# A change to a kernel

A Trainium2 kernel in Tile. Each change is traced through the code before it is run; then its result is given, and at the end why.

## The inputs

From the reference program:

~~~python
D_MODEL = 1024
BATCH = 1
SEQ = 1024
DEPTH = 2
HEAD_DIM = 64
ROPE_THETA = 10000.0
EPS = 1e-6
N_MIXERS = 2
DIL_GROUPS = ((128, 1), (512, 4), (2048, 16))
N_DIL_GROUPS = len(DIL_GROUPS)
DIL_HEADS = D_MODEL // HEAD_DIM
DIL_WIDTH = DIL_HEADS * HEAD_DIM
DIL_IN = 3 * N_DIL_GROUPS * DIL_WIDTH + DIL_WIDTH
DIFF_HEADS = D_MODEL // HEAD_DIM // 2
DIFF_QK_DIM = HEAD_DIM
DIFF_V_DIM = 2 * HEAD_DIM
DIFF_WIDTH = DIFF_HEADS * DIFF_V_DIM
DIFF_QK_WIDTH = 2 * DIFF_HEADS * DIFF_QK_DIM
DIFF_IN = 2 * DIFF_QK_WIDTH + 2 * DIFF_WIDTH
Q_BLOCK = 128
N_DIL_LAYERS = (DEPTH + 1) // 2
N_DIFF_LAYERS = DEPTH // 2
kernel_name = "hybrid_dilated_diff_attention_trunk"
_drawn_inputs = setup_inputs
def setup_inputs(seed: int = 0) -> dict:
    key = jax.random.key(seed)
    ks = jax.random.split(key, 12)
    f32 = jnp.float32
    x = jax.random.normal(ks[0], (BATCH, SEQ, D_MODEL), f32)
    norm_pre = 1.0 + 0.05 * jax.random.normal(ks[1], (DEPTH, D_MODEL), f32)
    norm_post = 1.0 + 0.05 * jax.random.normal(ks[2], (DEPTH, D_MODEL), f32)
    dil_w_in = jax.random.normal(ks[3], (N_DIL_LAYERS, D_MODEL, DIL_IN), f32) * D_MODEL ** -0.5
    dil_w_out = jax.random.normal(ks[4], (N_DIL_LAYERS, DIL_WIDTH, D_MODEL), f32) * DIL_WIDTH ** -0.5
    diff_w_in = jax.random.normal(ks[5], (N_DIFF_LAYERS, D_MODEL, DIFF_IN), f32) * D_MODEL ** -0.5
    diff_w_out = jax.random.normal(ks[6], (N_DIFF_LAYERS, DIFF_WIDTH, D_MODEL), f32) * DIFF_WIDTH ** -0.5
    diff_lambda_q1 = 0.1 * jax.random.normal(ks[7], (N_DIFF_LAYERS, DIFF_QK_DIM), f32)
    diff_lambda_k1 = 0.1 * jax.random.normal(ks[8], (N_DIFF_LAYERS, DIFF_QK_DIM), f32)
    diff_lambda_q2 = 0.1 * jax.random.normal(ks[9], (N_DIFF_LAYERS, DIFF_QK_DIM), f32)
    diff_lambda_k2 = 0.1 * jax.random.normal(ks[10], (N_DIFF_LAYERS, DIFF_QK_DIM), f32)
    diff_subln = 1.0 + 0.05 * jax.random.normal(ks[11], (N_DIFF_LAYERS, DIFF_V_DIM), f32)
    return {"x": x, "norm_pre": norm_pre, "norm_post": norm_post,
            "dil_w_in": dil_w_in, "dil_w_out": dil_w_out,
            "diff_w_in": diff_w_in, "diff_w_out": diff_w_out,
            "diff_lambda_q1": diff_lambda_q1, "diff_lambda_k1": diff_lambda_k1,
            "diff_lambda_q2": diff_lambda_q2, "diff_lambda_k2": diff_lambda_k2,
            "diff_subln": diff_subln}
def setup_inputs(seed=0):
    import zlib
    import numpy as np
    out = dict(_drawn_inputs(seed))
    spreads = {}
    factors = {'diff_lambda_q2': 23.962,
     'diff_lambda_k2': 46.168,
     'diff_lambda_q1': 8.0,
     'diff_lambda_k1': 8.0}
    for name, (base, spread) in spreads.items():
        noise = np.random.default_rng([zlib.crc32(name.encode()), seed]).standard_normal(out[name].shape)
        drawn = base * np.exp(spread * noise) if base else spread * noise
        out[name] = __import__('jax').numpy.asarray(drawn.astype(out[name].dtype))
    for name, factor in factors.items():
        out[name] = (out[name] * factor).astype(out[name].dtype)
    return out
~~~

## The kernel

This version passes the check below.

~~~python
import math
from contextlib import ExitStack
import numpy as np
import concourse.bass as bass
import concourse.tile as tile
from concourse import mybir
from concourse._compat import with_exitstack
F32 = mybir.dt.float32
F32R = mybir.dt.float32r
AF = mybir.ActivationFunctionType
ALU = mybir.AluOpType
AX = mybir.AxisListType
PSUM = bass.MemoryType.PSUM
DRAM = bass.MemoryType.DRAM
P = 128
T = 1024
D = 1024
KT = D // P
NB = T // P
HD = 64
NG = 3
EPS = 1e-6
NEG = -1.0e30
QSCALE = HD ** -0.5
LAMBDA_INIT = 0.8 - 0.6 * math.exp(-0.3 * 1)
SQ_SHIFT = 2.0 ** -32
SQ_CLAMP = 2.0 ** 72
SQ_LIMIT = 2.0 ** 64
LEAD0, RATE0, LATE0 = 1.9, 2.2, 2
LEAD1, RATE1, LATE1 = 2.2, 1.05, 2
def tables():
    tok = np.arange(T)
    expo = -np.arange(0, HD, 2, dtype=np.float32) / np.float32(HD)
    freqs = np.power(np.float32(10000.0), expo).astype(np.float32)
    ang = (tok.astype(np.float32)[None, :] * freqs[:, None]).astype(np.float32)
    cos, sin = np.cos(ang).astype(np.float32), np.sin(ang).astype(np.float32)
    sc = np.float32(QSCALE)
    cos = np.stack([cos * sc, cos * sc, cos, cos], axis=1).reshape(128, T)
    sin = np.stack([sin * sc, sin * sc, sin, sin], axis=1).reshape(128, T)
    def add(ok):
        return np.where(ok, 0.0, NEG).astype(np.float32)
    p = np.arange(128)
    prev = add(p[None, :] >= p[:, None])
    cur = add(p[None, :] <= p[:, None])
    pair = add((p[None, :] <= p[:, None]) & ((p[None, :] - p[:, None]) % 2 == 0))
    zero = np.zeros((128, 512), np.float32)
    return {
        "cos": np.ascontiguousarray(cos),
        "sin": np.ascontiguousarray(sin),
        "masks": np.ascontiguousarray(np.concatenate([prev, cur, pair], axis=1)),
        "maskd": np.ascontiguousarray(np.concatenate([zero, cur], axis=1)),
        "ident": np.eye(128, dtype=np.float32),
    }
@with_exitstack
def trunk(ctx: ExitStack, tc: tile.TileContext, a: dict, out: bass.AP):
    nc = tc.nc
    ctx.enter_context(tc.manual_schedule(engines={mybir.EngineType.PE}))
    x_v = a["x"][0].rearrange("(n p) c -> n p c", p=P)
    out_v = out[0].rearrange("(n p) c -> n p c", p=P)
    dram = ctx.enter_context(tc.tile_pool(name="dram", bufs=1, space=DRAM))
    v0_d = dram.tile([NG, 16, NB, P, P], F32, name="v0_d")
    v1_d = dram.tile([8, NB, P, 2 * P], F32, name="v1_d")
    st_d = dram.tile([16, NG, 2, T], F32, name="st_d")
    wt_d = dram.tile([16, NG, T], F32, name="wt_d")
    y_d = [dram.tile([KT, P, T], F32, name=f"y_d{l}") for l in range(2)]
    sil_d = [dram.tile([KT, P, T], F32, name=f"sil_d{l}") for l in range(2)]
    qk_d = dram.tile([32, 4, 2, 32, T], F32, name="qk_d")
    h1_d = dram.tile([NB, P, D], F32, name="h1_d")
    keep = ctx.enter_context(tc.tile_pool(name="keep", bufs=1))
    wp = ctx.enter_context(tc.tile_pool(name="wp", bufs=3))
    ps = ctx.enter_context(tc.tile_pool(name="ps", bufs=2, space=PSUM))
    XH = keep.tile([P, KT, T], F32R, name="XH")
    XL = keep.tile([P, KT, T], F32R, name="XL")
    ident = keep.tile([P, P], F32, name="ident")
    nc.sync.dma_start(ident, a["ident"])
    half_neg = keep.tile([P, 4], F32, name="half_neg")
    nc.vector.memset(half_neg, -0.5)
    def low(eng, o, full, hi):
        eng.tensor_tensor(o, full, hi.bitcast(F32), ALU.subtract)
    turn = [0]
    def alt():
        turn[0] += 1
        return nc.vector if turn[0] % 2 else nc.gpsimd
    def rstd(pool, ss, scale, tag):
        v = pool.tile([P, 1], F32, tag=tag + "v", name="v")
        r = pool.tile([P, 1], F32, tag=tag + "r", name="r")
        nc.vector.tensor_scalar(v, ss, scale, EPS, ALU.mult, ALU.add)
        nc.gpsimd.tensor_tensor(r, v, half_neg[:, 0:1], ALU.pow)
        return r
    def normed(pool, rows, g_b):
        ss = pool.tile([P, 1], F32, tag="ss", name="ss")
        xn = pool.tile([P, D], F32, tag="xn", name="xn")
        nc.scalar.activation(xn, rows, AF.Square, accum_out=ss)
        r = rstd(pool, ss, 1.0 / D, "pre")
        nc.vector.scalar_tensor_tensor(xn, rows, r, g_b, ALU.mult, ALU.mult)
        return xn
    def to_xt(xn, n, tag):
        for c in range(2):
            pt = ps.tile([P, 512], F32, tag=tag, name="pt_x")
            for j in range(4):
                kt = 4 * c + j
                nc.tensor.transpose(
                    out=pt[:, ts(j)], in_=xn[:, ts(kt)], identity=ident
                )
            src = pt.rearrange("p (j q) -> p j q", j=4)
            hi = XH[:, 4 * c : 4 * c + 4, ts(n)]
            nc.scalar.copy(hi, src)
            low(nc.vector, XL[:, 4 * c : 4 * c + 4, ts(n)], src, hi)
    def exp_table():
        tc.keep_in_program_order(nc.scalar.preload_act_table_set("exp_and_others"))
    def ts(j, w=P):
        return slice(j * w, (j + 1) * w)
    def bcast_row(pool, src, tag):
        t = pool.tile([P, D], F32, tag=tag, name=tag, bufs=1)
        nc.sync.dma_start(t, src.partition_broadcast(P))
        return t
    def raw_tile(shape):
        return wp.tile(shape, F32, tag="raw", name="raw", bufs=2)
    def w_tiles(shape):
        return (
            wp.tile(shape, F32R, tag="wh", name="wh"),
            wp.tile(shape, F32R, tag="wl", name="wl"),
        )
    def split(wh, wl, raw, eng=None):
        nc.scalar.copy(wh, raw)
        low(eng or alt(), wl, raw, wh)
    def w_cols(w, c0, nc_):
        return w[:, c0 : c0 + nc_].rearrange("(k p) c -> p k c", p=P)
    def load_cols(w, c0):
        raw = raw_tile([P, KT, P])
        nc.sync.dma_start(raw, w_cols(w, c0, P))
        return raw
    def v_unit(w, c0, xh_, xl_, dst):
        parts = []
        for c in range(2):
            raw = raw_tile([P, 4, 256])
            nc.sync.dma_start(
                raw, w[4 * c * P : 4 * (c + 1) * P, c0 : c0 + 256].rearrange("(k p) c -> p k c", p=P)
            )
            wh, wl = w_tiles([P, 4, 256])
            split(wh, wl, raw, nc.vector)
            parts.append((wh, wl))
        for b2 in range(NB // 2):
            pv = ps.tile([P, 512], F32, tag="pj", name="pv")
            k = 0
            for c in range(2):
                for e in range(2):
                    o = pv[:, ts(e, 256)]
                    for j in range(4):
                        wh, wl = (t[:, j, :] for t in parts[c])
                        xh, xl = (t[:, 4 * c + j, ts(2 * b2 + e)] for t in (xh_, xl_))
                        for l, r_ in ((xh, wh), (xh, wl), (xl, wh)):
                            nc.tensor.matmul(o, lhsT=l, rhs=r_, start=k == 0, stop=k == 6 * KT - 1,
                                             skip_group_check=True)
                            k += 1
                            yield 256
            dst(b2, pv)
    written = set()
    def qk_unit(pool, unit, w, cq, ck, sub=1, on_pool=False):
        raws = [load_cols(w, cq), load_cols(w, ck)]
        tiles = []
        for half in range(2):
            wh, wl = w_tiles([P, KT, P])
            for s, raw in enumerate(raws):
                src = raw.rearrange("p k (h e f) -> p k h e f", h=2, e=2)[:, :, :, half, :]
                dh = wh.rearrange("p k (f s h) -> p k s h f", s=2, h=2)[:, :, s]
                dl = wl.rearrange("p k (f s h) -> p k s h f", s=2, h=2)[:, :, s]
                split(dh, dl, src)
            tiles.append((wh, wl))
        r = pool.tile([P, 2, T], F32, tag="r", name="r", bufs=1)
        for c in range(2):
            tok = ts(c, 512)
            pp = []
            for half in range(2):
                o = ps.tile([P, 512], F32, tag="pj", name="pqk")
                yield from project(o, *tiles[half], tok)
                pp.append(o)
            nat = (lambda t: t) if sub == 1 else (lambda t: t.rearrange("p (a r) -> p a r", r=sub))
            put = lambda t: t.rearrange("p (r c a) -> p c a r", r=sub, c=2)[:, c]
            if sub == 1:
                put = lambda t: t[:, tok]
            x, eng = pp, nc.vector
            if on_pool:
                x, eng = [pool.tile([P, 512], F32, tag="x", name="x") for _ in range(2)], nc.gpsimd
                for i in range(2):
                    nc.scalar.copy(x[i], pp[i])
            t1, t2, t3, t4 = (
                pool.tile([P, 512], F32, tag="t", name="t", bufs=3 - on_pool) if i < 2 or not on_pool
                else x[i - 2] for i in range(4))
            eng.tensor_mul(t1, x[0], cos[:, tok])
            eng.tensor_mul(t3, x[0], sin[:, tok])
            eng.tensor_mul(t2, x[1], sin[:, tok])
            nc.gpsimd.tensor_sub(put(r[:, 0, :]), nat(t1), nat(t2))
            eng.tensor_mul(t4, x[1], cos[:, tok])
            nc.gpsimd.tensor_add(put(r[:, 1, :]), nat(t4), nat(t3))
        written.add(unit)
        for e in range(2):
            nc.sync.dma_start(qk_d[unit, :, e].rearrange("s f t -> f s t"), r[:, e, :])
    def heads_in(pool, unit, h):
        stack = []
        for s in range(2):
            t = pool.tile([P, T], F32, tag="qs", name="qs")
            src = qk_d[unit, 2 * s + h].rearrange("e f t -> (e f) t")
            for i in range(2):
                nc.sync.dma_start(t[64 * i : 64 * i + 64], src)
            stack.append(t)
        qs, ks = stack
        qh, ql, ka = (pool.tile([P, T], F32R, tag=t, name=t) for t in ("qh", "ql", "ka"))
        nc.scalar.copy(qh, qs)
        nc.scalar.copy(ka, ks)
        low(nc.gpsimd, ql, qs, qh)
        low(nc.vector, ka[64:], ks[64:], ka[64:])
        return qh, ql, ka
    def project(o, wh, wl, tok):
        k = 0
        for kt in range(KT):
            for l, r_ in ((wh, XH), (wh, XL), (wl, XH)):
                nc.tensor.matmul(o, lhsT=l[:, kt, :], rhs=r_[:, kt, tok], start=k == 0, stop=k == 3 * KT - 1)
                k += 1
                yield 512
    def gate_unit(pool, layer, w, c0, f, among_exp=False):
        raw = load_cols(w, c0)
        wh, wl = w_tiles([P, KT, P])
        split(wh, wl, raw)
        for c in range(2):
            o = ps.tile([P, 512], F32, tag="pj", name="pg")
            yield from project(o, wh, wl, ts(c, 512))
            s = pool.tile([P, 512], F32, tag="sil", name="sil", bufs=1 if among_exp else 3)
            if among_exp:
                nc.scalar.activation(s, o, AF.Exp, scale=-1.0)
                nc.vector.tensor_scalar_add(s, s, 1.0)
                for j in range(2):
                    nc.vector.reciprocal(s[:, ts(j, 256)], s[:, ts(j, 256)])
                nc.vector.tensor_mul(s, s, o)
            else:
                nc.scalar.activation(s, o, AF.Silu)
            nc.sync.dma_start(sil_d[layer][f, :, ts(c, 512)], s)
        written.add(("gate", layer, f))
    def run(gen):
        for _ in gen:
            pass
    class Filler:
        def __init__(self, gen):
            self.gen, self.credit = gen, 0.0
        def __call__(self, cycles):
            self.credit += cycles
            while self.gen is not None and self.credit > 0:
                try:
                    cost = next(self.gen)
                except StopIteration:
                    self.gen = None
                    return
                if cost is None:
                    self.credit = 0.0
                    return
                self.credit -= cost
        def until(self, unit):
            while unit not in written:
                self.credit -= next(self.gen)
        def rest(self):
            if self.gen is not None:
                run(self.gen)
                self.gen = None
    stored = set()
    def put_y(layer, kt, c, y):
        tok = ts(c, 512)
        if kt == KT - 1:
            nc.scalar.copy(XH[:, kt, tok], y)
            low(nc.vector, XL[:, kt, tok], y, XH[:, kt, tok])
        else:
            nc.sync.dma_start(y_d[layer][kt, :, tok], y)
            if c:
                stored.add((layer, kt))
    def out_block(n, banks, kt, wh, wl):
        for k, (l, r_) in enumerate(((XH, wh), (XH, wl), (XL, wh))):
            for c in range(2):
                nc.tensor.matmul(
                    banks[c], lhsT=l[:, kt, ts(n)], rhs=r_[:, ts(c, 512)],
                    start=kt == 0 and k == 0, stop=kt == KT - 1 and k == 2,
                )
                yield 512
    def out_banks(n):
        return [ps.tile([P, 512], F32, tag=("pj", "s", "pt")[n % 3], name="po") for _ in range(2)]
    def out_weights(pool, w, kt):
        raw = raw_tile([P, D])
        nc.sync.dma_start(raw, w[ts(kt), :])
        if pool is None:
            wh, wl = w_tiles([P, D])
        else:
            wh, wl = (pool.tile([P, D], F32R, tag=f"{t}{kt}", name=t, bufs=1) for t in ("owh", "owl"))
        split(wh, wl, raw)
        return wh, wl
    def out_first(layer, w, banks):
        banks += out_banks(0)
        for kt in range(KT - 1):
            while (layer, kt) not in stored:
                yield None
            yr = raw_tile([P, T])
            nc.sync.dma_start(yr, y_d[layer][kt])
            split(XH[:, kt, :], XL[:, kt, :], yr)
            yield from out_block(0, banks, kt, *out_weights(None, w, kt))
    RESIDENT = 6
    def out_rest(pool, w, banks, finish):
        later, ws = [], {}
        for blocks in ((1, 2), (3, 4), (5, 6), (7,)):
            bs = {n: out_banks(n) for n in blocks}
            for kt in range(KT):
                if kt < RESIDENT and kt not in ws:
                    ws[kt] = out_weights(pool, w, kt)
                wt = ws[kt] if kt in ws else out_weights(None, w, kt)
                if blocks[0] == 1 and kt == KT - 1:
                    run(out_block(0, banks, kt, *wt))
                    later.append(finish(0, *banks))
                for n in blocks:
                    run(out_block(n, bs[n], kt, *wt))
            ready, later = later, []
            for n in blocks:
                later.append(finish(n, *bs[n]))
            if blocks == (7,):
                return ready + later
            for f in ready:
                if f is not None:
                    f()
    def post_norm(pool, p0, p1, g_b, res):
        s2 = pool.tile([P, 2], F32, tag="s2", name="s2")
        ss = pool.tile([P, 1], F32, tag="pss", name="pss")
        t = pool.tile([P, D], F32, tag="pn", name="pn")
        for c, p_ in enumerate((p0, p1)):
            nc.scalar.activation(t[:, ts(c, 512)], p_, AF.Square, accum_out=s2[:, c : c + 1])
        nc.vector.tensor_add(ss, s2[:, 0:1], s2[:, 1:2])
        r = rstd(pool, ss, 1.0 / D, "post")
        for c, p_ in enumerate((p0, p1)):
            nc.vector.scalar_tensor_tensor(
                t[:, ts(c, 512)], p_, r, g_b[:, ts(c, 512)], ALU.mult, ALU.mult
            )
        nc.gpsimd.tensor_add(t, t, res)
        return t
    w0 = a["dil_w_in"][0]
    SUB = (1, 4, 8)
    def by_residue(t, sub):
        return t.rearrange("p (a r) -> p r a", r=sub)
    with tc.tile_pool(name="v0", bufs=3) as vp:
        XBH = vp.tile([P, KT, T], F32R, name="XBH", bufs=1)
        XBL = vp.tile([P, KT, T], F32R, name="XBL", bufs=1)
        def values0(g, quads):
            xh_, xl_ = (XH, XL) if g == 0 else (XBH, XBL)
            for qd in quads:
                def dst(b2, pv, qd=qd):
                    vs = vp.tile([P, 2, 4, 2, HD], F32R, tag="v", name="vs")
                    src = pv.rearrange("p (b h f) -> p (b h) f", b=2, h=4)
                    hi = vs.rearrange("p b h e f -> p (b h) e f")
                    nc.scalar.copy(hi[:, :, 0, :], src)
                    low(nc.vector, hi[:, :, 1, :], src, hi[:, :, 0, :])
                    for e in range(2):
                        nc.sync.dma_start(
                            v0_d[g, 4 * qd : 4 * qd + 4, 2 * b2 + e].rearrange("h k c -> k h c"),
                            vs[:, e].rearrange("p h e f -> p h (e f)").bitcast(F32),
                        )
                yield from v_unit(w0, 2 * NG * D + g * D + qd * 256, xh_, xl_, dst)
        def reorder(sub):
            for kt in range(KT):
                for i, (d_, s_) in enumerate(((XBH, XH), (XBL, XL))):
                    o = d_[:, kt, :].rearrange("p (r a) -> p r a", r=sub)
                    v = by_residue(s_[:, kt, :], sub).bitcast(F32)
                    if i == 0:
                        nc.scalar.copy(o, v)
                    else:
                        alt().tensor_copy(o, v)
        with tc.tile_pool(name="start", bufs=2) as sp:
            g_b = bcast_row(sp, a["norm_pre"][0], "g_b")
            v = values0(0, (0,))
            for n in range(NB):
                xb = sp.tile([P, D], F32, tag="xb", name="xb")
                nc.sync.dma_start(xb, x_v[n])
                to_xt(normed(sp, xb, g_b), n, "pt")
                if n >= 2 and n % 2 == 0:
                    for _ in range(48):
                        next(v)
            run(v)
        run(values0(0, (1,)))
        reorder(SUB[1])
        for f in range(4):
            run(gate_unit(vp, 0, w0, 3 * NG * D + f * P, f))
        run(values0(1, range(4)))
        reorder(SUB[2])
        for f in range(4, 8 - LATE0):
            run(gate_unit(vp, 0, w0, 3 * NG * D + f * P, f))
        run(values0(0, (2, 3)))
        run(values0(2, range(4)))
    cos = keep.tile([P, T], F32, name="cos")
    sin = keep.tile([P, T], F32, name="sin")
    nc.sync.dma_start(cos, a["cos"])
    nc.sync.dma_start(sin, a["sin"])
    exp_table()
    with tc.tile_pool(name="l0", bufs=2) as lp:
        masks = lp.tile([P, 384], F32, tag="masks", name="masks", bufs=1)
        nc.sync.dma_start(masks, a["masks"])
        mask = [masks[:, 0:256], masks[:, 0:256], masks[:, 256:384]]
        class Head:
            def __init__(self, pr, g, h):
                self.pr, self.g, self.h = pr, g, h
                self.pb, self.pt, self.parts = {}, {}, {}
            def load(self):
                self.fin = heads_in(lp, NG * self.pr + self.g, self.h)
                self.vt = lp.tile([P, NB, P], F32R, tag="v", name="vt")
                nc.sync.dma_start(
                    self.vt.bitcast(F32), v0_d[self.g, 2 * self.pr + self.h].rearrange("b k c -> k b c"))
            def column(self, b):
                return 4 * (b % 2) + b // 2 if self.g == 1 else b
            def keys(self, b):
                alone = self.g == 2 or (b == 0 if self.g == 0 else b % 2 == 0)
                return (b, 1) if alone else (b - 1, 2)
            def scores(self, c):
                qh, ql, ka = self.fin
                st = self.st
                sc = ps.tile([P, 512], F32, tag="s", name="sc")
                pm = lp.tile([P, 512], F32, tag="pm", name="pm", bufs=4)
                nm = lp.tile([P, 2], F32, tag="nm", name="nm")
                cost = 0
                jobs = []
                for b in (2 * c, 2 * c + 1):
                    k0, nk = self.keys(b)
                    w_ = nk * P
                    cols = slice(256 * (b % 2), 256 * (b % 2) + w_)
                    kv = ka[:, k0 * P : k0 * P + w_]
                    for k, q in enumerate((qh, ql)):
                        nc.tensor.matmul(sc[:, cols], lhsT=q[:, ts(b)], rhs=kv, start=k == 0, stop=k == 1)
                        cost += 256
                    for i in range(nk):
                        self.pb[b, k0 + i] = pm[:, cols.start + i * P : cols.start + (i + 1) * P]
                    jobs.append((b % 2, cols, w_, self.column(b)))
                for e, cols, w_, j in jobs:
                    m = mask[self.g]
                    nc.vector.tensor_tensor_reduce(
                        pm[:, cols], sc[:, cols], m[:, m.shape[1] - w_ :], 1.0, -3.0e38,
                        ALU.add, ALU.max, st[:, 0, j : j + 1])
                    nc.vector.tensor_scalar_mul(nm[:, e : e + 1], st[:, 0, j : j + 1], -1.0)
                    nc.scalar.activation(
                        pm[:, cols], pm[:, cols], AF.Exp, bias=nm[:, e : e + 1],
                        accum_out=st[:, 1, j : j + 1])
                return cost
            def transposes(self, c):
                tp = ps.tile([P, 512], F32, tag="pt", name="tp")
                n = 0
                for kb in (2 * c, 2 * c + 1):
                    for b in (kb, kb + 1):
                        if (b, kb) in self.pb:
                            self.pt[kb, b] = n
                            nc.tensor.transpose(out=tp[:, ts(n)], in_=self.pb.pop((b, kb)), identity=ident)
                            n += 1
                w_ = n * P
                ph = lp.tile([P, 512], F32R, tag="ph", name="ph")
                pl = lp.tile([P, 512], F32R, tag="pl", name="pl")
                nc.scalar.copy(ph[:, :w_], tp[:, :w_])
                low(nc.vector, pl[:, :w_], tp[:, :w_], ph[:, :w_])
                self.parts[c] = (ph, pl)
                return 256 * n
            def product(self, c):
                cost = 0
                if c == 0:
                    self.up = [None, None]
                for kb in (2 * c, 2 * c + 1):
                    for half in range(2):
                        qs = [b for b in range(4 * half, 4 * half + 4) if (kb, b) in self.pt]
                        if not qs:
                            continue
                        first = self.up[half] is None
                        if first:
                            self.up[half] = ps.tile([P, 512], F32, tag="u", name="up")
                        at = self.pt[kb, qs[0]]
                        for src in self.parts[c]:
                            nc.tensor.matmul(
                                self.up[half][:, (qs[0] - 4 * half) * P : (qs[-1] + 1 - 4 * half) * P],
                                lhsT=self.vt[:, kb, :], rhs=src[:, at * P : (at + len(qs)) * P],
                                start=first, stop=False, skip_group_check=True)
                            first = False
                            cost += 256
                if c % 2:
                    self.store(c // 2)
                return cost
            def store(self, half):
                up, g = self.up[half], self.g
                ul = lp.tile([HD, 512], F32, tag="ul", name="ul", bufs=1)
                nc.scalar.copy(ul, up[HD:, :])
                uo = self.u[HD * self.h : HD * self.h + HD, :]
                n_ = SUB[g] // 2
                v = uo[:, ts(half, 512)] if g == 0 else by_residue(uo, SUB[g])[:, n_ * half : n_ * (half + 1), :]
                o3 = (lambda t: t) if g == 0 else (lambda t: t.rearrange("p (r a) -> p r a", r=n_))
                nc.vector.tensor_add(v, o3(up[:HD, :]), o3(ul))
        def put_stats(pr, g, st):
            if g == 0:
                tp = ps.tile([P, 512], F32, tag="pt", name="tps")
                nc.tensor.transpose(out=tp[:32, :P], in_=st.rearrange("p h e b -> p (h e b)"), identity=ident)
                sr = lp.tile([32, P], F32, tag="sr", name="sr")
                nc.vector.tensor_copy(sr, tp[:32, :P])
            for h in range(2):
                for e in range(2):
                    row = st_d[2 * pr + h, g, e]
                    if g == 0:
                        nc.sync.dma_start(
                            row.rearrange("(b q) -> b q", b=8), sr[16 * h + 8 * e : 16 * h + 8 * e + 8, :])
                    elif g == 1:
                        nc.sync.dma_start(
                            row.rearrange("(f q r) -> q f r", f=2, r=4),
                            st[:, h, e, :].rearrange("p (f r) -> p f r", f=2))
                    else:
                        nc.sync.dma_start(row.rearrange("(q r) -> q r", r=8), st[:, h, e, :])
        def joint(pr):
            s = lp.tile([P, NG, 2, 16], F32, tag="js", name="js")
            for h in range(2):
                nc.sync.dma_start(
                    s[64 * h : 64 * h + 64],
                    st_d[2 * pr + h].rearrange("g e (p i) -> p g e i", i=16))
            m, den = s[:, :, 0, :], s[:, :, 1, :]
            mx = lp.tile([P, 16], F32, tag="jm", name="jm")
            e = lp.tile([P, NG, 16], F32, tag="je", name="je")
            nc.vector.tensor_max(mx, m[:, 0, :], m[:, 1, :])
            nc.vector.tensor_max(mx, mx, m[:, 2, :])
            for g in range(NG):
                nc.vector.tensor_sub(e[:, g, :], m[:, g, :], mx)
            nc.scalar.activation(e, e, AF.Exp)
            nc.vector.tensor_mul(den, den, e)
            nc.vector.tensor_add(mx, den[:, 0, :], den[:, 1, :])
            nc.vector.tensor_add(mx, mx, den[:, 2, :])
            nc.vector.reciprocal(mx, mx)
            for g in range(NG):
                nc.vector.tensor_mul(e[:, g, :], e[:, g, :], mx)
            for h in range(2):
                nc.sync.dma_start(
                    wt_d[2 * pr + h].rearrange("g (p i) -> p g i", i=16), e[64 * h : 64 * h + 64])
        def combine(pr, us):
            fill.until(("gate", 0, pr))
            for c in range(2):
                tok = ts(c, 512)
                for g in range(NG):
                    wb = lp.tile([P, 512], F32, tag="wb", name="wb", bufs=3)
                    for h in range(2):
                        nc.sync.dma_start(
                            wb[64 * h : 64 * h + 64], wt_d[2 * pr + h, g, tok].partition_broadcast(64))
                    alt().tensor_mul(us[g][:, tok], us[g][:, tok], wb)
                sil = lp.tile([P, 512], F32, tag="sil_in", name="sil_in", bufs=1)
                nc.sync.dma_start(sil, sil_d[0][pr, :, tok])
                y = us[0][:, tok]
                nc.gpsimd.tensor_add(y, y, us[1][:, tok])
                nc.gpsimd.tensor_add(y, y, us[2][:, tok])
                nc.vector.tensor_mul(y, y, sil)
                put_y(0, pr, c, y)
        units = [(pr, g) for pr in range(8) for g in range(NG)]
        def filler0():
            for i, (pr, g) in enumerate(units):
                yield from qk_unit(lp, i, w0, g * D + pr * P, NG * D + g * D + pr * P, SUB[g])
            for f in range(8 - LATE0, 8):
                yield from gate_unit(lp, 0, w0, 3 * NG * D + f * P, f, True)
            yield from out_first(0, a["dil_w_out"][0], banks)
        heads = [Head(pr, g, h) for pr, g in units for h in range(2)]
        us, stats = {}, {}
        banks = []
        fill = Filler(filler0())
        fill(LEAD0 * 96 * 512)
        fill.credit = 0.0
        fill.until(0)
        heads[0].load()
        nst = 4 * len(heads)
        for i in range(nst + 3):
            if i < nst:
                hd, c = heads[i // 4], i % 4
                if c == 0 and hd.h == 0:
                    stats[hd.pr, hd.g] = lp.tile([P, 2, 2, NB], F32, tag="st", name="st")
                    us[hd.pr, hd.g] = lp.tile([P, T], F32, tag="u", name="u", bufs=3)
                if c == 0:
                    hd.st, hd.u = stats[hd.pr, hd.g][:, hd.h], us[hd.pr, hd.g]
                if c == 1 and i // 4 + 1 < len(heads):
                    nxt = heads[i // 4 + 1]
                    fill.until(NG * nxt.pr + nxt.g)
                    nxt.load()
                fill(RATE0 * hd.scores(c))
            if 0 <= i - 2 < nst:
                hd, c = heads[(i - 2) // 4], (i - 2) % 4
                fill(RATE0 * hd.transposes(c))
                if c == 3 and hd.h == 1:
                    put_stats(hd.pr, hd.g, stats.pop((hd.pr, hd.g)))
                    if hd.g == NG - 1:
                        joint(hd.pr)
            if 0 <= i - 3 < nst:
                hd, c = heads[(i - 3) // 4], (i - 3) % 4
                fill(RATE0 * hd.product(c))
                if c == 3 and hd.h == 1 and hd.g == NG - 1:
                    combine(hd.pr, [us.pop((hd.pr, g)) for g in range(NG)])
        fill.rest()
    with tc.tile_pool(name="o0", bufs=2) as op:
        gp = bcast_row(op, a["norm_post"][0], "gp")
        gn = bcast_row(op, a["norm_pre"][1], "gn")
        def finish0(n, p0, p1):
            xb = op.tile([P, D], F32, tag="xb", name="xb")
            nc.sync.dma_start(xb, x_v[n])
            h = post_norm(op, p0, p1, gp, xb)
            nc.sync.dma_start(h1_d[n], h)
            xn = normed(op, h, gn)
            return lambda: to_xt(xn, n, "u")
        held = out_rest(op, a["dil_w_out"][0], banks, finish0)
        w1 = a["diff_w_in"][0]
        with tc.tile_pool(name="v1", bufs=3) as vp:
            ones = keep.tile([P, 1], F32, name="ones")
            nc.vector.memset(ones, 1.0)
            subln = keep.tile([P, 1], F32, name="subln")
            nc.sync.dma_start(subln, a["diff_subln"][0].rearrange("(d o) -> d o", o=1))
            nc.vector.tensor_scalar_mul(subln, subln, (1.0 - LAMBDA_INIT) * SQ_SHIFT)
            lqk = []
            for nm_ in ("q1", "k1", "q2", "k2"):
                t = vp.tile([P, HD], F32, tag="l" + nm_, name="l" + nm_, bufs=1)
                nc.sync.dma_start(t, a["diff_lambda_" + nm_][0].partition_broadcast(P))
                lqk.append(t)
            lsum = vp.tile([P, 2], F32, tag="lsum", name="lsum", bufs=1)
            for i in range(2):
                nc.vector.tensor_tensor_reduce(
                    lqk[2 * i], lqk[2 * i], lqk[2 * i + 1], 1.0, 0.0, ALU.mult, ALU.add, lsum[:, i : i + 1])
            nc.scalar.activation(lsum, lsum, AF.Exp)
            neg_lam = keep.tile([P, 1], F32, name="neg_lam")
            nc.vector.tensor_sub(neg_lam, lsum[:, 0:1], lsum[:, 1:2])
            nc.vector.tensor_scalar(neg_lam, neg_lam, LAMBDA_INIT, -1.0, ALU.add, ALU.mult)
            for v2 in range(4):
                def dst(b2, pv, v2=v2):
                    vs = vp.tile([P, 2, 2, 2, P], F32R, tag="v", name="vs")
                    src = pv.rearrange("p (b h f) -> p (b h) f", b=2, h=2)
                    hi = vs.rearrange("p b h e f -> p (b h) e f")
                    nc.scalar.copy(hi[:, :, 0, :], src)
                    low(nc.vector, hi[:, :, 1, :], src, hi[:, :, 0, :])
                    for e in range(2):
                        nc.sync.dma_start(
                            v1_d[2 * v2 : 2 * v2 + 2, 2 * b2 + e].rearrange("h k c -> k h c"),
                            vs[:, e].rearrange("p h e f -> p h (e f)").bitcast(F32),
                        )
                v = v_unit(w1, 2 * D + v2 * 256, XH, XL, dst)
                if v2 == 0:
                    for n, f in zip((96, 0, 48), held):
                        for _ in range(n):
                            next(v)
                        f()
                run(v)
            for f in range(8 - LATE1):
                run(gate_unit(vp, 1, w1, 3 * D + f * P, f))
    exp_table()
    with tc.tile_pool(name="l1", bufs=2) as lp:
        md = lp.tile([P, 640], F32, tag="md", name="md", bufs=1)
        nc.sync.dma_start(md, a["maskd"])
        class DiffHead:
            def __init__(self, h):
                self.h = h
                self.sq, self.r = {}, {}
                self.pm, self.pt, self.bank = {}, {}, [None, None]
            def load(self, part):
                fill.until(24 + self.h)
                if part == 0:
                    self.den = lp.tile([P, NB], F32, tag="den", name="den")
                    self.fin = []
                    self.vt = []
                    for j in range(2):
                        vt = lp.tile([P, 4, 2, P], F32R, tag="v", name="vt", bufs=3)
                        nc.sync.dma_start(
                            vt.bitcast(F32),
                            v1_d[self.h, 4 * j : 4 * j + 4].rearrange("b k (e c) -> k b e c", e=2))
                        self.vt.append(vt)
                self.fin.append(heads_in(lp, 24 + self.h, part))
            def scores(self, i, s):
                wq = (i + 1) * P
                qh, ql, ka = self.fin[s]
                pm = lp.tile([P, T], F32, tag=f"pm{s}", name=f"pm{s}", bufs=4 - 3 * s)
                mx = lp.tile([P, 4], F32, tag=f"mx{s}", name=f"mx{s}")
                den = self.den[:, i : i + 1] if s == 0 else mx[:, 3:4]
                nch = (wq + 511) // 512
                cost = 0
                for j in range(nch):
                    w_ = min(512, wq - 512 * j)
                    sc = ps.tile([P, 512], F32, tag="s", name="sc")
                    kv = ka[:, 512 * j : 512 * j + w_]
                    for k, q in enumerate((qh, ql)):
                        nc.tensor.matmul(sc[:, :w_], lhsT=q[:, ts(i)], rhs=kv, start=k == 0, stop=k == 1)
                        cost += max(w_, 256)
                    m_ = md[:, 640 - w_ :] if j == nch - 1 else md[:, :512]
                    nc.vector.tensor_tensor_reduce(
                        pm[:, 512 * j : 512 * j + w_], sc[:, :w_], m_, 1.0, -3.0e38,
                        ALU.add, ALU.max, mx[:, j : j + 1])
                if nch == 2:
                    nc.vector.tensor_max(mx[:, 0:1], mx[:, 0:1], mx[:, 1:2])
                nc.vector.tensor_scalar(
                    mx[:, 2:3], mx[:, 0:1], -1.0, (s - 1) * 10 * math.log(2.0), ALU.mult, ALU.add)
                nc.scalar.activation(pm[:, :wq], pm[:, :wq], AF.Exp, bias=mx[:, 2:3], accum_out=den)
                if s == 0:
                    self.pm[i] = pm
                else:
                    p0, k = self.pm[i], mx[:, 2:3]
                    nc.vector.reciprocal(den, den)
                    nc.vector.scalar_tensor_tensor(
                        k, den, neg_lam, self.den[:, i : i + 1], ALU.mult, ALU.mult)
                    nc.vector.scalar_tensor_tensor(
                        p0[:, :wq], pm[:, :wq], k, p0[:, :wq], ALU.mult, ALU.add)
                return cost
            def transposes(self, c, k2):
                tp = ps.tile([P, 512], F32, tag="pt", name="tp")
                ph = lp.tile([P, 512], F32R, tag="ph", name="ph")
                pl = lp.tile([P, 512], F32R, tag="pl", name="pl")
                spans, used = [], 0
                for kb in (2 * k2, 2 * k2 + 1):
                    qs = [i for i in (2 * c, 2 * c + 1) if i >= kb]
                    for e, i in enumerate(qs):
                        nc.tensor.transpose(
                            out=tp[:, ts(used + e)], in_=self.pm[i][:, ts(kb)], identity=ident)
                    spans.append((kb, used, len(qs)))
                    used += len(qs)
                w_ = used * P
                nc.scalar.copy(ph[:, :w_], tp[:, :w_])
                low(nc.vector, pl[:, :w_], tp[:, :w_], ph[:, :w_])
                self.pt[c, k2] = (ph, pl, spans)
                return 256 * used
            def product(self, c, k2):
                half = c // 2
                if c % 2 == 0 and k2 == 0:
                    self.bank[half] = ps.tile([P, 512], F32, tag="u", name="ob")
                oc = self.bank[half][:, ts(c % 2, 256)]
                ph, pl, spans = self.pt.pop((c, k2))
                cost = 0
                for kb, at, n in spans:
                    cols = slice(at * P, (at + n) * P)
                    for k, (e, src) in enumerate(((0, ph), (1, ph), (0, pl))):
                        nc.tensor.matmul(
                            oc[:, 256 - n * P :], lhsT=self.vt[kb // 4][:, kb % 4, e, :], rhs=src[:, cols],
                            start=kb == 0 and k == 0, stop=kb == 2 * c + 1 and k == 2,
                            skip_group_check=True)
                        cost += 256
                if c % 2 and k2 == c:
                    self.squares(half)
                return cost
            def squares(self, half):
                os_ = lp.tile([P, 512], F32, tag="os", name="os_")
                sq = lp.tile([P, 512], F32, tag="sq", name="sq")
                nc.scalar.copy(os_, self.bank[half])
                nc.vector.tensor_scalar(sq, os_, SQ_CLAMP, -SQ_CLAMP, ALU.min, ALU.max)
                nc.scalar.activation(sq, sq, AF.Square, scale=SQ_SHIFT)
                self.sq[half] = (os_, sq)
            def norm(self, half):
                sq = self.sq[half][1]
                sm = ps.tile([P, 512], F32, tag="pt", name="sm")
                for j in range(4):
                    nc.tensor.matmul(sm[:, j : j + 1], lhsT=sq[:, ts(j)], rhs=ones, start=True, stop=True)
                d2, v, r = (lp.tile([P, 4], F32, tag=f"n{t}", name=f"n{t}") for t in "dvr")
                den = self.den[:, ts(half, 4)]
                nc.vector.tensor_mul(d2, den, den)
                nc.vector.tensor_scalar_mul(v, d2, EPS * SQ_SHIFT * SQ_SHIFT)
                nc.vector.scalar_tensor_tensor(v, sm[:, 0:4], 1.0 / P, v, ALU.mult, ALU.add)
                nc.vector.scalar_tensor_tensor(d2, d2, SQ_LIMIT, sm[:, 0:4], ALU.mult, ALU.is_gt)
                nc.gpsimd.tensor_tensor(r, v, half_neg, ALU.pow)
                nc.vector.tensor_mul(r, r, d2)
                self.r[half] = r
                return 512
            def gate(self, half):
                fill.until(("gate", 1, self.h))
                os_, r = self.sq.pop(half)[0], self.r.pop(half)
                rt = ps.tile([P, 512], F32, tag="pt", name="rt")
                for j in range(4):
                    nc.tensor.transpose(
                        out=rt[:, ts(j)], in_=r[:, j : j + 1].to_broadcast([P, P]), identity=ident)
                nc.vector.scalar_tensor_tensor(os_, os_, subln, rt, ALU.mult, ALU.mult)
                sil = lp.tile([P, 512], F32, tag="sil_in", name="sil_in", bufs=1)
                nc.sync.dma_start(sil, sil_d[1][self.h, :, ts(half, 512)])
                nc.gpsimd.tensor_mul(os_, os_, sil)
                put_y(1, self.h, half, os_)
                return 1024
        def filler1():
            for h in range(8):
                yield from qk_unit(lp, 24 + h, w1, h * P, D + h * P, on_pool=True)
            for f in range(8 - LATE1, 8):
                yield from gate_unit(lp, 1, w1, 3 * D + f * P, f, True)
            yield from out_first(1, a["diff_w_out"][0], banks)
        heads = [DiffHead(h) for h in range(8)]
        banks = []
        fill = Filler(filler1())
        fill(LEAD1 * 96 * 512)
        fill.credit = 0.0
        fill.until(24)
        heads[0].load(0)
        heads[0].load(1)
        pairs = [(hd, c) for hd in heads for c in range(4)]
        norms = []
        for i in range(len(pairs) + 3):
            first, second = [], []
            if i < len(pairs):
                hd, c = pairs[i]
                for b in (2 * c, 2 * c + 1):
                    for s in range(2):
                        first.append(lambda hd=hd, b=b, s=s: hd.scores(b, s))
                if c >= 2 and hd.h < 7:
                    nxt = heads[hd.h + 1]
                    first.insert(2, lambda nxt=nxt, c=c: nxt.load(c - 2) or 0)
            if 0 <= i - 1 < len(pairs):
                hd, c = pairs[i - 1]
                for k2 in range(c + 2):
                    if k2 <= c:
                        second.append(lambda hd=hd, c=c, k2=k2: hd.transposes(c, k2))
                    if k2 >= 1:
                        second.append(lambda hd=hd, c=c, k2=k2: hd.product(c, k2 - 1))
                if c % 2:
                    norms.append((i + 1, lambda hd=hd, c=c: hd.norm(c // 2)))
                    norms.append((i + 2, lambda hd=hd, c=c: hd.gate(c // 2)))
            for n, f in [v for v in norms if v[0] == i]:
                second.insert(len(second) // 2, f)
                norms.remove((n, f))
            jobs = sorted(
                [((j + 0.5) / len(l) * (0.55, 1.0)[k], k, f)
                 for k, l in enumerate((first, second)) for j, f in enumerate(l)],
                key=lambda v: v[:2])
            for _, _, job in jobs:
                fill(RATE1 * job())
        fill.rest()
    with tc.tile_pool(name="o1", bufs=2) as op:
        gp = bcast_row(op, a["norm_post"][1], "gp")
        def finish1(n, p0, p1):
            hb = op.tile([P, D], F32, tag="hb", name="hb")
            nc.sync.dma_start(hb, h1_d[n])
            o = post_norm(op, p0, p1, gp, hb)
            nc.sync.dma_start(out_v[n], o)
        out_rest(op, a["diff_w_out"][0], banks, finish1)
_INS = ["x", "norm_pre", "norm_post", "dil_w_in", "dil_w_out", "diff_w_in", "diff_w_out",
        "diff_lambda_q1", "diff_lambda_k1", "diff_lambda_q2", "diff_lambda_k2", "diff_subln"]
_OUT = (1, T, D)
def kernel(**inputs):
    import concourse.bacc as bacc
    from concourse.bass_utils import run_bass_kernel_spmd
    nc = bacc.Bacc("TRN2", target_bir_lowering=False, num_devices=1)
    arrays, aps = {}, {}
    host = {n: np.ascontiguousarray(inputs[n]) for n in _INS}
    host.update(tables())
    for name, arr in host.items():
        arrays[f"in_{name}_dram"] = arr
        aps[name] = nc.dram_tensor(
            f"in_{name}_dram", arr.shape, mybir.dt.from_np(arr.dtype), kind="ExternalInput").ap()
    out = nc.dram_tensor("out_0_dram", _OUT, F32, kind="ExternalOutput").ap()
    with tile.TileContext(nc, schedule_with_timeline_sim=True) as tc:
        trunk(tc, aps, out)
    r = run_bass_kernel_spmd(nc, [arrays], core_ids=[0])
    return r.results[0]["out_0_dram"]
TCARGS=dict(schedule_with_timeline_sim=True)
~~~

## The check

Each version is built for the chip and then run in the instruction-level simulator with its race detector on. The run must end, and the outputs must be finite and agree with the reference within bounds. A version can fail by a data race, a semaphore race, a deadlock, NaN or inf, wrong values, a read of memory that it has not written, or a refusal by the build. The simulator fills memory that was never written with NaN and refuses most reads of bytes that still belong to an earlier tile. Tile gives a tile its slot at its first write; tiles of one tag take their slots in the order in which the code first writes them, while other ready work may be reordered; a deadlock over slots is found when the kernel is built.

## Change 1, to the kernel above

~~~diff
--- before.py
+++ after.py
@@ -227,11 +227,13 @@
             yield from project(o, wh, wl, ts(c, 512))
             s = pool.tile([P, 512], F32, tag="sil", name="sil", bufs=1 if among_exp else 3)
             if among_exp:
+                t = pool.tile([P, 512], F32, tag="t", name="t", bufs=3 - layer)
                 nc.scalar.activation(s, o, AF.Exp, scale=-1.0)
-                nc.vector.tensor_scalar_add(s, s, 1.0)
-                for j in range(2):
-                    nc.vector.reciprocal(s[:, ts(j, 256)], s[:, ts(j, 256)])
-                nc.vector.tensor_mul(s, s, o)
+                nc.scalar.copy(t, o)
+                nc.gpsimd.tensor_scalar(s, s, 1.0, None, ALU.add)
+                for j in range(4):
+                    nc.vector.reciprocal(s[:, ts(j)], s[:, ts(j)])
+                nc.gpsimd.tensor_mul(s, s, t)
             else:
                 nc.scalar.activation(s, o, AF.Silu)
             nc.sync.dma_start(sil_d[layer][f, :, ts(c, 512)], s)
@@ -303,6 +305,7 @@
     def out_rest(pool, w, banks, finish):
         later, ws = [], {}
         for blocks in ((1, 2), (3, 4), (5, 6), (7,)):
+            ready, later = later, []
             bs = {n: out_banks(n) for n in blocks}
             for kt in range(KT):
                 if kt < RESIDENT and kt not in ws:
@@ -313,7 +316,6 @@
                     later.append(finish(0, *banks))
                 for n in blocks:
                     run(out_block(n, bs[n], kt, *wt))
-            ready, later = later, []
             for n in blocks:
                 later.append(finish(n, *bs[n]))
             if blocks == (7,):
@@ -392,7 +394,8 @@
     nc.sync.dma_start(cos, a["cos"])
     nc.sync.dma_start(sin, a["sin"])
     exp_table()
-    with tc.tile_pool(name="l0", bufs=2) as lp:
+    early0 = tc.tile_pool(name="early0", bufs=2, side="right")
+    with tc.tile_pool(name="l0", bufs=2) as lp, early0 as ep:
         masks = lp.tile([P, 384], F32, tag="masks", name="masks", bufs=1)
         nc.sync.dma_start(masks, a["masks"])
         mask = [masks[:, 0:256], masks[:, 0:256], masks[:, 256:384]]
@@ -401,7 +404,7 @@
                 self.pr, self.g, self.h = pr, g, h
                 self.pb, self.pt, self.parts = {}, {}, {}
             def load(self):
-                self.fin = heads_in(lp, NG * self.pr + self.g, self.h)
+                self.fin = heads_in(ep, NG * self.pr + self.g, self.h)
                 self.vt = lp.tile([P, NB, P], F32R, tag="v", name="vt")
                 nc.sync.dma_start(
                     self.vt.bitcast(F32), v0_d[self.g, 2 * self.pr + self.h].rearrange("b k c -> k b c"))
@@ -548,9 +551,9 @@
         units = [(pr, g) for pr in range(8) for g in range(NG)]
         def filler0():
             for i, (pr, g) in enumerate(units):
-                yield from qk_unit(lp, i, w0, g * D + pr * P, NG * D + g * D + pr * P, SUB[g])
+                yield from qk_unit(ep, i, w0, g * D + pr * P, NG * D + g * D + pr * P, SUB[g])
             for f in range(8 - LATE0, 8):
-                yield from gate_unit(lp, 0, w0, 3 * NG * D + f * P, f, True)
+                yield from gate_unit(ep, 0, w0, 3 * NG * D + f * P, f, True)
             yield from out_first(0, a["dil_w_out"][0], banks)
         heads = [Head(pr, g, h) for pr, g in units for h in range(2)]
         us, stats = {}, {}
@@ -587,7 +590,7 @@
                 if c == 3 and hd.h == 1 and hd.g == NG - 1:
                     combine(hd.pr, [us.pop((hd.pr, g)) for g in range(NG)])
         fill.rest()
-    with tc.tile_pool(name="o0", bufs=2) as op:
+    with tc.tile_pool(name="ow0", bufs=1, side="right") as owp, tc.tile_pool(name="o0", bufs=2) as op:
         gp = bcast_row(op, a["norm_post"][0], "gp")
         gn = bcast_row(op, a["norm_pre"][1], "gn")
         def finish0(n, p0, p1):
@@ -597,7 +600,7 @@
             nc.sync.dma_start(h1_d[n], h)
             xn = normed(op, h, gn)
             return lambda: to_xt(xn, n, "u")
-        held = out_rest(op, a["dil_w_out"][0], banks, finish0)
+        held = out_rest(owp, a["dil_w_out"][0], banks, finish0)
         w1 = a["diff_w_in"][0]
         with tc.tile_pool(name="v1", bufs=3) as vp:
             ones = keep.tile([P, 1], F32, name="ones")
@@ -640,7 +643,8 @@
             for f in range(8 - LATE1):
                 run(gate_unit(vp, 1, w1, 3 * D + f * P, f))
     exp_table()
-    with tc.tile_pool(name="l1", bufs=2) as lp:
+    early1 = tc.tile_pool(name="early1", bufs=2, side="right")
+    with tc.tile_pool(name="l1", bufs=2) as lp, early1 as ep:
         md = lp.tile([P, 640], F32, tag="md", name="md", bufs=1)
         nc.sync.dma_start(md, a["maskd"])
         class DiffHead:
@@ -660,7 +664,7 @@
                             vt.bitcast(F32),
                             v1_d[self.h, 4 * j : 4 * j + 4].rearrange("b k (e c) -> k b e c", e=2))
                         self.vt.append(vt)
-                self.fin.append(heads_in(lp, 24 + self.h, part))
+                self.fin.append(heads_in(ep, 24 + self.h, part))
             def scores(self, i, s):
                 wq = (i + 1) * P
                 qh, ql, ka = self.fin[s]
@@ -767,9 +771,9 @@
                 return 1024
         def filler1():
             for h in range(8):
-                yield from qk_unit(lp, 24 + h, w1, h * P, D + h * P, on_pool=True)
+                yield from qk_unit(ep, 24 + h, w1, h * P, D + h * P, on_pool=True)
             for f in range(8 - LATE1, 8):
-                yield from gate_unit(lp, 1, w1, 3 * D + f * P, f, True)
+                yield from gate_unit(ep, 1, w1, 3 * D + f * P, f, True)
             yield from out_first(1, a["diff_w_out"][0], banks)
         heads = [DiffHead(h) for h in range(8)]
         banks = []
@@ -811,14 +815,14 @@
             for _, _, job in jobs:
                 fill(RATE1 * job())
         fill.rest()
-    with tc.tile_pool(name="o1", bufs=2) as op:
+    with tc.tile_pool(name="ow1", bufs=1, side="right") as owp, tc.tile_pool(name="o1", bufs=2) as op:
         gp = bcast_row(op, a["norm_post"][1], "gp")
         def finish1(n, p0, p1):
             hb = op.tile([P, D], F32, tag="hb", name="hb")
             nc.sync.dma_start(hb, h1_d[n])
             o = post_norm(op, p0, p1, gp, hb)
             nc.sync.dma_start(out_v[n], o)
-        out_rest(op, a["diff_w_out"][0], banks, finish1)
+        out_rest(owp, a["diff_w_out"][0], banks, finish1)
 _INS = ["x", "norm_pre", "norm_post", "dil_w_in", "dil_w_out", "diff_w_in", "diff_w_out",
         "diff_lambda_q1", "diff_lambda_k1", "diff_lambda_q2", "diff_lambda_k2", "diff_subln"]
 _OUT = (1, T, D)
~~~

### Trace

1. The hunks.
- `gate_unit`, `among_exp` branch: a new SBUF tile `t` (tag `t`, [128, 512] fp32, `bufs=3 - layer`), a ScalarE copy of PSUM `o` (tag `pj`) into it, the add and multiply moved to GpSimd, four reciprocals of 128 columns.
- `out_rest`, two hunks: `ready, later = later, []` moves from after the `kt` loop to the top of the group. This touches the time of `to_xt` (writes to `XH`, `XL`, PSUM tag `u`), tag `xn` in `op`, and `held`.
- Layer 0: a new pool `early0` (`bufs=2`, `side="right"`) takes `qs`, `qh`, `ql`, `ka` from `heads_in`, `r`, `t` from `qk_unit`, `sil`, `t` from `gate_unit`.
- `ow0` (`bufs=1`, right) takes `owh{kt}`, `owl{kt}`, `kt` 0 to 5.
- Layer 1: `early1` and `ow1` likewise, with tag `x` added.

2. Gate operands. Does GpSimd now touch PSUM? The Trainium skill, "PSUM — Partial Sum Buffer", says GpSimd has no access to it. `nc.gpsimd.tensor_scalar(s, s, 1.0, None, ALU.add)` and `nc.gpsimd.tensor_mul(s, s, t)` use only the SBUF tiles `s` and `t`. `nc.scalar.copy(t, o)` writes all 512 columns of `t` before the multiply reads them. Both readers of `o` are now on ScalarE, so no second engine reads that bank. `ts(j)` for `j` 0 to 3 covers columns 0 to 511. The value is still `o / (1 + exp(-o))`. The signature of `tensor_scalar` is not printed, so the form with `None` and one ALU op cannot be tested from these lines. The chain on `s` runs ScalarE, GpSimd, VectorE, GpSimd, DMA on one tile, and each link is a tile dependency that Tile tracks.

3. Tag `t`. Does the new tile disagree with `qk_unit` on `bufs`? There it is `bufs=3 - on_pool`. Layer 0 has `on_pool=False`, giving 3, and `3 - 0` is 3. Layer 1 has `on_pool=True`, giving 2, and `3 - 1` is 2. The shape is the same and both calls now pass `ep`. The filler runs the gate units after the last `qk_unit`, and each gate `t` is released by its own multiply, which waits on no later `t`. No slot cycle forms.

4. Pools and space. The moved tags keep `bufs=2` by default, the depth that `lp` gave them, and `r`, `t`, `sil` carry their own `bufs`. The resident weights carry `bufs=1` in `out_weights`, so `owp` holds 12 tiles of 4 KiB, 48 KiB per partition, the bytes that `op` held before. No tag is added, so the totals per phase are unchanged. `ow0` opens on the right after `early0` closes, and each `owh`/`owl` tile is fully written by `split` before `out_block` reads it. How the builder treats `side="right"` is not in the printed lines.

5. `out_rest` for layer 0, before the change. Call the closures f0 to f7; fn is `to_xt(xn, n, "u")`, which overwrites `XH[:, :, ts(n)]` and `XL[:, :, ts(n)]`.
- Group (1,2): f0 is appended at `kt == 7`; the swap gives ready=[f0]; later=[f1,f2]; f0 runs.
- Group (3,4): ready=[f1,f2]; later=[f3,f4]; f1, f2 run.
- Group (5,6): f3, f4 run.
- Group (7,): returns [f5,f6,f7].

6. After the change.
- Group (1,2): ready=[], later=[]; f0 is appended at `kt == 7`, then f1, f2; nothing runs.
- Group (3,4): ready=[f0,f1,f2]; after its matmuls `finish(3)` and `finish(4)` are traced, then f0, f1, f2 run.
- Group (5,6): ready=[f3,f4].
- Group (7,): returns [f5,f6,f7].

`held` is the same list, so `zip((96, 0, 48), held)` is unaffected. Every fn still follows the matmuls that read block n as `lhsT`. Only f0 moves: one group later in program order.

7. Does the delay of f0 exhaust the tag `xn`? `normed` makes `xn = pool.tile([P, D], F32, tag="xn", name="xn")` in `op`, which has `bufs=2`. Its first write is `nc.scalar.activation(xn, rows, AF.Square, accum_out=ss)`; its last readers are the eight `nc.tensor.transpose` calls of fn. Slots go in write order: xn0 and xn1 take both, xn2 needs the release of xn0, xn3 that of xn1. The line `tc.manual_schedule(engines={mybir.EngineType.PE})` names TensorE as scheduled by hand, which reads as program order for its instructions; its definition is not printed. Before the change f0 stood on TensorE directly after group (1,2), so xn0 was freed before group (3,4). Now the transposes of f0 stand behind all matmuls of group (3,4), and the write of xn2 waits for them.

8. Do the matmuls of group (3,4) depend on xn2? `out_banks(n)` takes tag `("pj", "s", "pt")[n % 3]`, two tiles of a tag with two slots. Block 3 takes `pj` from block 0, block 4 takes `s` from block 1. Those are released by `post_norm` of blocks 0 and 1, whose last PSUM reads are the `scalar_tensor_tensor` lines. `finish(0)` and `finish(1)` need xn0 and xn1, which have slots, and `post_norm` precedes `normed` anyway. The banks are free of xn2.

9. The streamed weights. With `RESIDENT = 6`, `kt` 6 and 7 call `out_weights(None, w, kt)` in every group: a DMA into `raw`, then `nc.scalar.copy(wh, raw)` and `low` on VectorE or GpSimd. These come after the xn2 write in program order on ScalarE. If ScalarE had to issue in program order, the copy would sit behind the blocked Square, TensorE would stall at `kt == 6`, and f0 would never run. Only TensorE is under the manual schedule; ready work of other tags may be reordered, and `raw`, `wh`, `wl` share no tag with `xn`. Their slots come from `wp` and are released by earlier matmuls and splits. The copy can pass the blocked Square, so group (3,4) can finish.

10. Other tags held by the blocked `normed` of block 2. `pn` for block 2 (`h`) stays live until xn2 is finished; `pn` for block 3 needs the slot of block 1, released once xn1 and the `h1_d[1]` store are done. `post_norm` of block 3 can proceed, block 4 waits for `pn` of block 2, hence for f0. On TensorE f0, f1, f2 come before group (5,6). f0 needs xn0 and tag `u`, free since `fill.rest()`. f1 needs xn1. f2 needs xn2, written after f0. Group (5,6) needs `pt` from block 2 (`post_norm`, done) and `pj` from block 3. f3 needs xn3 (slot of xn1), f4 needs xn4 (slot of xn2, `pn` freed). Group (7,) takes `s` from block 4. Every wait points to an instruction earlier on TensorE, so the chain stays acyclic. From f3 on the order equals the earlier one.

11. Layer 1. `finish1` returns `None`; `if f is not None` skips the entries, and the returned list is dropped.

12. Weighing. No fault follows from the printed lines. The riskiest change is the later f0 with two `xn` slots: it is closed by `bs = {n: out_banks(n) for n in blocks}` drawing `pj` and `s` from blocks 0 and 1, and by the weight split using tags other than `xn`. A slot deadlock found at build is the first possible fault, should ScalarE be held behind xn2; a refusal over `side="right"` placement or the `None` scalar ranks next. The forecast is a pass.

Verdict before the run: it passes the check (chance of passing: 76 in 100).

### Result

The version passed the check.

## Why change 1 passed

A near version deadlocked:

~~~text
DeadlockException: Deadlock detected!
Tile vt_3928 (needed by I-3929, InstDMACopy from kernel.py::409) is waiting for a slot of tag 'v' of pool 'l0' (bufs=2); all of that tag's slots are held by vt_3711, vt_3746.
Tile sil_in_5060 (needed by I-5061, InstDMACopy from kernel.py::545) is waiting for a slot of tag 'sil_in' (without tag= or offset=, a tile's tag is its name) of pool 'l0' (bufs=1); all of that tag's slots are held by sil_in_5042.
Tile t_3509 (needed by I-3514, InstTensorTensor from kernel.py::192) is waiting for a slot of tag 't' (without tag= or offset=, a tile's tag is its name) of pool 'early0' (bufs=2); all of that tag's slots are held by t_3508, t_3510.
[cut]
~~~

From that version to this one:

~~~diff
--- before.py
+++ after.py
@@ -186,5 +186,5 @@
                     nc.scalar.copy(x[i], pp[i])
             t1, t2, t3, t4 = (
-                pool.tile([P, 512], F32, tag="t", name="t") if i < 2 or not on_pool
+                pool.tile([P, 512], F32, tag="t", name="t", bufs=3 - on_pool) if i < 2 or not on_pool
                 else x[i - 2] for i in range(4))
             eng.tensor_mul(t1, x[0], cos[:, tok])
@@ -228,5 +228,5 @@
             s = pool.tile([P, 512], F32, tag="sil", name="sil", bufs=1 if among_exp else 3)
             if among_exp:
-                t = pool.tile([P, 512], F32, tag="t", name="t")
+                t = pool.tile([P, 512], F32, tag="t", name="t", bufs=3 - layer)
                 nc.scalar.activation(s, o, AF.Exp, scale=-1.0)
                 nc.scalar.copy(t, o)
~~~

The place where the near version failed is tag `t` in the new pool `early0`, whose default is `bufs=2`. In layer 0 `qk_unit` makes all four of `t1, t2, t3, t4` from that tag. The code writes them in the order `t1`, `t3`, `t2`. The only reader of `t1` is `nc.gpsimd.tensor_sub(put(r[:, 0, :]), nat(t1), nat(t2))`, which needs `t2`; the only reader of `t3` is the `tensor_add`, which needs `t4`.

With two slots `t1` and `t3` take both, `t2` gets none, and nothing is released. The message shows this: t_3509 waits on tag 't' of 'early0' (bufs=2), held by t_3508 and t_3510. Line 192 is `eng.tensor_mul(t2, x[1], sin[:, tok])`, so t_3509 is `t2`, and the tiles made just before and just after it are `t1` and `t3`. The waits on 'v' and 'sil_in' likely follow from that stall. The build found the deadlock, so no program existed.

The rule comes from the code and the message: tiles of a tag get slots in write order, so the tag needs as many slots as tiles live together. `bufs=3 - on_pool` gives 3: `t2` takes the third slot, the subtraction frees `t1` and `t2`, and `t4` follows. In layer 1 `t3` and `t4` are the `x` tiles, so 2 suffices. The new gate tile joins this tag, and `bufs=3 - layer` gives it the same depths, 3 and 2. No run of a version that alters only one of the two lines is shown.

On a chip. No chip run of this version is shown, and a pass in the simulator leaves that open.

The trace in hindsight. Step 3 decided it: it matched `3 - layer` to `3 - on_pool` in both layers, though it did not count the three `t` tiles live together in `qk_unit`. Steps 7 to 10 closed the later f0 against two `xn` slots. Step 2 rested on the unprinted signature of `tensor_scalar`, step 4 on the unprinted handling of `side="right"`, steps 7 and 9 on the unprinted scope of `tc.manual_schedule`. The pass settles, for the build and the simulator, that the `None` scalar and the right-side pools are accepted and that no slot cycle forms over `xn`.

To carry over. When a change adds a tile to an existing tag or moves a tag to another pool, count the tiles of that tag that are live together, in write order, for each branch. Check that every `tile()` call of the tag gives the same depth, and at least that count where the release of an earlier tile waits on a later tile of the tag, as `t1` waits on `t2` here, since the pool's default may be smaller.
